# Multi-block transformer: adaptive modulation, attention, convolution, pooling and feed-forward stages

A Trainium2 kernel in Tile, and a series of changes to it. Each change is traced through the code, then its result is given.

Most fp32 products are computed with operands split into a high and a low F32R part: `Stream` loads weights into `wr` tiles on the SP queue, and `wsplit` makes `wh` on ScalarE and `wl` on GpSimd or VectorE. `chunks` accumulates projections into "mm" PSUM banks, one weight unit and one token tile per entry, and a group's closing chunks schedule events that rotate, scale and split the results into "stk", "kst", "qst" and `v` tiles. `main_stream` flattens groups of chunks, delayed events and later transposes into one list of entries, and `weave` interleaves it with the attention slots S, N, T and V of `unit_slots`. Convolution taps advance through `tick` on VectorE beside this list. Tile orders accesses by their data dependencies and by the release of a tag's slots.

## The inputs

The reference program's inputs, by name, type and shape:

~~~text
x: float32 [1, 256, 1024]
c: float32 [1, 1024]
ctx: float32 [1, 256, 1024]
c_ctx: float32 [1024]
ada_w: float32 [2, 1024, 6144]
ada_b: float32 [2, 6144]
ln_g: float32 [2, 2, 1024]
ln_b: float32 [2, 2, 1024]
ev_w_in: float32 [1, 1024, 2304]
ev_w_out: float32 [1, 1024, 1024]
ev_q_gain: float32 [1, 64]
ev_k_gain: float32 [1, 64]
ev_rpb: float32 [1, 8, 15, 31]
od_w_in: float32 [1, 1024, 1280]
od_w_out: float32 [1, 1024, 1024]
od_sink: float32 [1, 16]
ffn_w_up: float32 [2, 1024, 5632]
ffn_conv_w: float32 [2, 3, 5632]
ffn_conv_b: float32 [2, 5632]
ffn_w_down: float32 [2, 2816, 1024]
c_2: float32 [1, 1024]
ctx_2: float32 [1, 256, 1024]
c_ctx_2: float32 [1024]
w_mod_2: float32 [2, 1024, 6144]
b_mod_2: float32 [2, 6144]
g_pre_mix_2: float32 [2, 1024]
g_post_mix_2: float32 [2, 1024]
w_in_2: float32 [2, 1024, 7680]
b_gate_2: float32 [2, 3072]
conv_w_2: float32 [2, 31, 512]
conv_b_2: float32 [2, 512]
conv_ln_g_2: float32 [2, 512]
conv_ln_b_2: float32 [2, 512]
w_conv_out_2: float32 [2, 512, 1024]
lam_q1_2: float32 [2, 64]
lam_k1_2: float32 [2, 64]
lam_q2_2: float32 [2, 64]
lam_k2_2: float32 [2, 64]
subln_g_2: float32 [2, 128]
w_attn_out_2: float32 [2, 1024, 1024]
w_pool_group_2: float32 [2, 4, 128, 128]
pool_scale_2: float32 [2, 512]
w_pool_out_2: float32 [2, 512, 1024]
w_out_2: float32 [2, 1024, 1024]
g_pre_ffn_2: float32 [2, 1024]
g_post_ffn_2: float32 [2, 1024]
w_ffn_in_2: float32 [2, 1024, 5632]
w_ffn_out_2: float32 [2, 2816, 1024]
~~~

## The kernel

This version passes the check below. Parts that the changes do not touch are left out, as marked.

~~~python
import math
from contextlib import ExitStack
import concourse.bass as bass
import concourse.tile as tile
from concourse import mybir
from concourse.masks import make_identity
F32 = mybir.dt.float32
F32R = mybir.dt.float32r
BF16 = mybir.dt.bfloat16
AF = mybir.ActivationFunctionType
ALU = mybir.AluOpType
AX = mybir.AxisListType.X
PSUM = bass.MemoryType.PSUM
P = 128
D = 1024
NFF = 22
ALPHA = 4 ** 0.25
NEG = -1e30
def swap16(ap):
    return ap.rearrange("p n (a b c) -> p n a b c", a=2, b=2)
class Stream:
    LOADS, SPLITS = 4, 2
    def __init__(self, b, pool_l):
        self.b, self.pool_l = b, pool_l
        self.items, self.raw, self.hl = [], {}, {}
    def add(self, ap, n, split=True):
        self.items.append((ap, n, split))
        return len(self.items) - 1
    def get(self, i, ahead=SPLITS):
        for j in range(i, min(i + self.LOADS, len(self.items))):
            if j not in self.raw:
                self.raw[j] = self.b.wload(self.items[j][0], self.items[j][1])
        for j in range(i, min(i + ahead + 1, len(self.items))):
            if j not in self.hl and self.items[j][2]:
                self.hl[j] = self.b.wsplit(self.raw[j], self.items[j][1], self.pool_l)
        return self.hl[i] if self.items[i][2] else self.raw[i]
class Builder:
    def __init__(self, tc, A, out, cut=None):
        self.tc, self.nc, self.A, self.out, self.cut = tc, tc.nc, A, out, cut
        self.uid = 0
    def mark(self, label):
        pass
    def nm(self, s):
        self.uid += 1
        return f"{s}_{self.uid}"
    def pool(self, st, name, space=None, side=None):
        kw = {} if space is None else {"space": space}
        if side is not None:
            kw["side"] = side
        return st.enter_context(self.tc.tile_pool(name=self.nm(name), bufs=1, **kw))
    def setup(self, st):
# ... lines 52 to 58 left out
        self.idn = cp.tile([P, P], F32, name="idn")
        make_identity(nc, self.idn)
        self.idr = cp.tile([P, P], F32R, name="idr")
        nc.vector.tensor_copy(self.idr, self.idn)
        self.idb = cp.tile([P, P], BF16, name="idb")
        nc.vector.tensor_copy(self.idb, self.idn)
        self.mhalf = cp.tile([P, 8], F32, name="mhalf")
# ... lines 66 to 69 left out
        for blk in (1, 2):
            c = cp.tile([P, 8, 2], F32, name=f"c{blk}")
            nc.scalar.dma_start(c, A[f"c{blk}"])
            s = cp.tile([P, 8, 32], F32, name=f"cs{blk}")
# ... lines 74 to 83 left out
    def psum(self, tag, dt=F32):
        pool, bufs = self.ps
        return pool.tile([P, 512], dt, tag=tag, name=self.nm(tag), bufs=bufs[tag])
    def wload(self, ap, n):
        w = self.wp.tile([P, 1024], F32, tag="wr", name=self.nm("wr"), bufs=4)
        self.nc.sync.dma_start(w[:, :n], ap)
        return w
    def wsplit(self, w, n, pool_l=False):
        nc, wp = self.nc, self.wp
        h = wp.tile([P, 1024], F32R, tag="wh", name=self.nm("wh"), bufs=3)
        l = wp.tile([P, 1024], F32R, tag="wl", name=self.nm("wl"), bufs=3)
        nc.scalar.copy(h[:, :n], w[:, :n])
        eng = nc.gpsimd if pool_l else nc.vector
        eng.tensor_tensor(l[:, :n], w[:, :n], h[:, :n], ALU.subtract)
        return h, l
    def wget(self, ap, n, pool_l=False):
        return self.wsplit(self.wload(ap, n), n, pool_l)
    def mm(self, o, s, m, start, stop):
        self.nc.tensor.matmul(o, s, m, start=start, stop=stop, skip_group_check=True)
    def mm3(self, o, sh, sl, mh, ml, start, stop):
        self.mm(o, sh, mh, start, False)
        self.mm(o, sh, ml, False, False)
        self.mm(o, sl, mh, False, stop)
    def ada(self, key, blk, w, b):
        nc = self.nc
        mod = self.cp.tile([P, 6, 2, 8], F32, name=self.nm("mod"))
        self.modT[key] = [mod[:, m] for m in range(6)]
        gd = self.dp.tile([2, 2, 4, 256], F32, name=self.nm("gd"))
# ... lines 112 to 114 left out
        for m in (1, 0, 2, 4, 3, 5):
            st = {}
            def prod(wt, m=m, k=0, st=st):
                if k == 0:
                    st["pa"] = self.psum("ax")
                    bt = self.cp.tile([P, 256], F32, tag="adab", name=self.nm("adab"), bufs=1)
                    bm = b[m * D:(m + 1) * D].rearrange("(j o n) -> j o n", j=4, o=1)
                    for j in range(4):
                        nc.gpsimd.dma_start(bt[32 * j:32 * j + 32, :], bm[j].broadcast_to([32, 256]))
                    st["bt"] = bt
                for j in range(4):
                    nc.tensor.matmul(st["pa"][32 * j:32 * j + 32, 0:256], cs[:, k, :], wt[:, j * 256:(j + 1) * 256],
                                     start=(k == 0), stop=(k == 7), skip_group_check=True, tile_position=(0, 32 * j))
            def bias(_, m=m, st=st):
                sb = self.cp.tile([P, 256], F32, tag="adas", name=self.nm("adas"), bufs=1)
# ... lines 130 to 147 left out
        return items
    def run_ada(self, items, n):
        for _ in range(n):
            if items:
                ap, f = items.pop(0)
                f(None if ap is None else self.wload(ap, D))
    def stream_ada(self, ws, items, n):
        res = []
        for _ in range(n):
# ... lines 157 to 164 left out
    def bcast(self, pool, ap, tag, bufs=1):
        t = pool.tile([P, D], F32, tag=tag, name=self.nm(tag), bufs=bufs)
        self.nc.scalar.dma_start(t, ap.broadcast_to([P, D]))
        return t
    def gate_bc(self, pool, key, which, r, tag):
        row = self.gate[key][which, r].rearrange("j n -> (j n)").rearrange("(o n) -> o n", o=1)
        return self.bcast(pool, row, tag)
    def small(self, shape, tag, bufs=4):
        return self.cp.tile(shape, F32, tag=tag, name=self.nm(tag), bufs=bufs)
# ... lines 174 to 189 left out
    def rstd_rms(self, mv, eps):
# ... lines 191 to 197 left out
        return r
    def AB(self, gT, bT, sh, sc):
        nc = self.nc
        a = self.small([P, 2, 8], "A", 2)
# ... lines 202 to 210 left out
    def new_hT(self):
        self.hH = [self.xp.tile([P, 2, 512], F32R, tag="hH", name=self.nm("hH"), bufs=4) for _ in range(4)]
        self.hL = [self.xp.tile([P, 2, 512], F32R, tag="hL", name=self.nm("hL"), bufs=4) for _ in range(4)]
# ... lines 214 to 220 left out
    def to_hT(self, pool, seg, z, ab):
# ... lines 222 to 224 left out
        for kp in range(4):
# ... lines 226 to 231 left out
            hf = pool.tile([P, 2, 256], F32, tag="hf", name=self.nm("hf"), bufs=2)
# ... lines 233 to 236 left out
    def rhs(self, k, c0, c1):
        return self.hH[k // 2][:, k % 2, c0:c1], self.hL[k // 2][:, k % 2, c0:c1]
    def mmT(self, units, stat, tiles, ncol, lag=0, pool_l=False, pack=False):
        if pack:
            two = [self.psum("mm") for _ in range(len(tiles) // 2)]
# ... lines 242 to 273 left out
        return banks
    def mmF(self, o, w, off, n, rhs):
        h, l = w
        for i in range(n):
            mh, ml = rhs(i)
            c = off + i * P
            self.mm3(o, h[:, c:c + P], l[:, c:c + P], mh, ml, i == 0, i == n - 1)
    def chunks(self, ws, units, stat, tiles, ncol, banks, pack=False):
        nk = sum(len(k) for _, k in units)
        ids = [(ws.add(ap, len(kcs) * ncol), kcs) for ap, kcs in units]
        done = {t: 0 for t in tiles}
        def chunk(ui, i, t):
            if ui == 0:
                if pack:
                    if i % 2 == 0:
                        banks["_"] = self.psum("mm")
                    banks[t] = banks["_"][:, (i % 2) * 256:(i % 2) * 256 + 256]
                else:
                    banks[t] = self.psum("mm")
            wid, kcs = ids[ui]
            h, l = ws.get(wid, 1 if pair and ui == len(units) - 1 and i < len(tiles) - 1 else Stream.SPLITS)
            o = banks[t][:, :ncol]
            for j, k in enumerate(kcs):
                sh, sl = stat(k, t)
                wh, wl = h[:, j * ncol:(j + 1) * ncol], l[:, j * ncol:(j + 1) * ncol]
                self.mm(o, sh, wh, done[t] == 0 and (not pack or i % 2 == 0), False)
                self.mm(o, sh, wl, False, False)
                done[t] += 1
                self.mm(o, sl, wh, False, done[t] == nk)
        n, nt = len(units), len(tiles)
        pair = n == 4
        order = [(u, i) for u in range(n - 2 if pair else n) for i in range(nt)]
        if pair:
            order += [(u, i) for i in range(nt) for u in (n - 2, n - 1)]
        return [[lambda u=u, i=i: chunk(u, i, tiles[i]), i if u == n - 1 else None] for u, i in order]
    def main_stream(self, groups):
        main, ready, pend = [], {}, []
        def later(d, f):
            while len(pend) <= d:
                pend.append([])
            pend[d].append(f)
        def entry(fs):
            def run():
                for f in fs:
                    f()
            main.append(run)
        for g, gr in enumerate(groups):
            flat = gr["rows"]
            extra = list(gr.get("extra", ()))
            ne = len(extra)
            for i, (c, t) in enumerate(flat):
                if t is not None:
                    for d, f in gr["evs"][t]:
                        later(d, f)
                entry([c] + (pend.pop(0) if pend else []))
                while extra and (ne - len(extra)) * len(flat) < ne * (i + 1):
                    entry([extra.pop(0)])
            lead = gr["lead"]
            for i, f in enumerate(gr["trs"]):
                later(lead + i, f)
            ready[g] = len(main) + lead + len(gr["trs"]) + 1 if gr["trs"] else 0
            if g + 1 < len(groups):
                ready[g] += sum(1 for _ in groups[g + 1].get("extra", ())) * (lead + len(gr["trs"])) // max(1, len(groups[g + 1]["rows"]))
        while pend:
            entry(pend.pop(0))
        for g in ready:
            ready[g] = min(ready[g], len(main))
        return main, ready
    def weave(self, main, slots, ready, tick=None):
        def step(i):
            main[i]()
# ... lines 345 to 361 left out
        while i < len(main):
            step(i)
            i += 1
    def unit_slots(self, units):
        n = len(units)
        plan = ((("S", 0), ("Fb", 3)), (("V", 2), ("Fc", 3)), (("N", 0), ("T", 1), ("F2", 3)))
        slots, g = [], 0
        for i in range(n + 3):
            if i < n:
                g = max(g, units[i][0])
            for slot in plan:
                fs = [units[i - d][1][s] for s, d in slot if 0 <= i - d < n and s in units[i - d][1]]
                if fs:
                    def run(fs=fs):
                        for f in fs:
                            f()
                    slots.append((g, run))
        return slots
    def rope(self, pool, o, src, cosT, sinT, n):
        nc = self.nc
        t2 = pool.tile([P, n, 64], F32, tag=f"rope2{n}", name=self.nm("rope2"), bufs=2)
# ... lines 383 to 386 left out
        nc.gpsimd.tensor_tensor(o, o, t2, ALU.add)
    def stack_h(self, q_st, k_st, fq, fk, nk, scale=None):
        nc = self.nc
        if q_st is not None:
            if scale is None:
                nc.scalar.copy(q_st[:, :, 0, :], fq)
            else:
                nc.scalar.mul(q_st[:, :, 0, :], fq, scale)
        if k_st is not None:
            nc.scalar.copy(k_st[:, :, 0:2, :], fk.rearrange("p n (o d) -> p n o d", o=1).broadcast_to([P, nk, 2, 64]))
    def stack_l(self, q_st, k_st, fq, fk, nk, scale=None):
        nc = self.nc
        if q_st is not None:
            if scale is None:
                nc.vector.tensor_tensor(q_st[:, :, 1, :], fq, q_st[:, :, 0, :], ALU.subtract)
            else:
                nc.vector.scalar_tensor_tensor(q_st[:, :, 1, :], fq, scale, q_st[:, :, 0, :], ALU.mult, ALU.subtract)
        if k_st is not None:
            fb = fk.rearrange("p n (o d) -> p n o d", o=1).broadcast_to([P, nk, 2, 64])
            nc.vector.tensor_tensor(k_st[:, :, 2:4, :], fb, k_st[:, :, 0:2, :], ALU.subtract)
    def tr_stack(self, dst, srcs, eng):
        nc = self.nc
        pt = self.psum("ax", F32R)
        n = len(srcs)
        for i, s in enumerate(srcs):
            nc.tensor.transpose(pt[:, i * P:(i + 1) * P], s, self.idr)
        if eng:
            nc.scalar.copy(dst, pt[:, :n * P])
        else:
            nc.vector.tensor_copy(dst, pt[:, :n * P])
    def tr_p(self, pool, srcs):
# ... lines 418 to 421 left out
        H = pool.tile([P, 512], F32R, tag="pth", name=self.nm("pth"), bufs=3)
        L = pool.tile([P, 512], F32R, tag="ptl", name=self.nm("ptl"), bufs=3)
# ... lines 424 to 426 left out
    def exp_p(self, pool, banks, nm, sm):
        ps = []
        for i, b in enumerate(banks):
# ... lines 430 to 432 left out
            else:
                full = pool.tile([P, 512], F32, tag="p", name=self.nm("p"), bufs=6)
# ... lines 435 to 438 left out
    def unit1(self, pool, q, ks, ctx, vs, o, first, last, close, extra=None, sink=None):
# ... lines 440 to 481 left out
        def V():
# ... lines 483 to 486 left out
            for k in range(n):
                H, L = st["pt"][k // 2]
# ... lines 489 to 496 left out
    def vecs(self, name, n, pool=None):
        t = (pool or self.cp).tile([P, n], F32, name=self.nm(name))
        self.nc.scalar.dma_start(t, self.A[name])
        return t
    def b1_start(self):
# ... lines 502 to 507 left out
        with ExitStack() as st:
            pool = self.pool(st, "start")
            xts = []
            for kp in range(4):
                xt = pool.tile([P, 2, 512], F32, name=self.nm("xT"))
                nc.sync.dma_start(xt, A["xT"][kp])
                xts.append(xt)
            for kp in range(4):
                hf = pool.tile([P, 2, 512], F32, tag="hfs", name=self.nm("hfs"), bufs=2)
# ... lines 517 to 525 left out
    def yT_tiles(self, pool, T):
        self.yT = [pool.tile([P, T], F32, name=self.nm("yT")) for _ in range(8)]
    def y_split(self, pool, T):
        self.yH = [pool.tile([P, T], F32R, name=self.nm("yH")) for _ in range(8)]
        self.yL = [pool.tile([P, T], F32R, name=self.nm("yL")) for _ in range(8)]
# ... lines 531 to 533 left out
    def even_mixer(self, pool, ada):
        nc, A = self.nc, self.A
        T = 512
        rc = pool.tile([P, 2, 64], F32, name="rc")
        rs = pool.tile([P, 2, 64], F32, name="rs")
        nc.gpsimd.dma_start(rc, A["rope_c"])
        nc.gpsimd.dma_start(rs, A["rope_s"])
        gq = pool.tile([P, 2, 2, 64], F32, name="gq")
        nc.gpsimd.dma_start(gq, A["qk_gain"].rearrange("(o a) b d -> o a b d", o=1).broadcast_to([P, 2, 2, 64]))
        nc.vector.tensor_scalar(gq[:, 0], gq[:, 0], 0.125, None, ALU.mult)
        gain = pool.tile([P, 5, 64], F32, name="gain5")
        gcos = pool.tile([P, 2, 5, 64], F32, name="gcos5")
        gsin = pool.tile([P, 2, 5, 64], F32, name="gsin5")
# ... lines 547 to 552 left out
        tiles = [0, 1, 2, 3]
        ws = Stream(self, True)
        def group(g):
            isA = g < 2
            nq, nk = (4, 1) if isA else (2, 2)
            banks, G = {}, {}
            rows = self.chunks(ws, [(A["ev_w"][g, u], [2 * u, 2 * u + 1]) for u in range(4)], self.hstat, tiles, 384, banks)
            def begin():
                v = pool.tile([P, 4, 2, 256], F32R, tag="v", name=self.nm("v"), bufs=3)
                if isA:
                    nc.gpsimd.memset(v[:, :, :, 0:64].bitcast(F32), 0.0)
                    nc.gpsimd.memset(v[:, :, :, 128:192].bitcast(F32), 0.0)
                else:
                    nc.gpsimd.memset(v[:, :, :, 64:192].bitcast(F32), 0.0)
                G["v"] = v
            def stack(t):
                stk = pool.tile([P, 768], F32R, tag="stk", name=self.nm("stk"), bufs=4)
                G["q", t] = stk[:, 0:nq * P].rearrange("p (n a d) -> p n a d", a=2, d=64)
                G["k", t] = stk[:, nq * P:768].rearrange("p (n a d) -> p n a d", a=4, d=64)
            def evA(t):
                def e1():
                    if t == 0:
                        begin()
                    src = banks[t][:, 0:320].rearrange("p (n d) -> p n d", d=64)
                    sq = pool.tile([P, 5, 64], F32, tag="sq", name=self.nm("sq"), bufs=2)
                    nc.scalar.activation(sq, src, AF.Square)
                    ss = self.small([P, 5], "ss")
                    nc.vector.reduce_sum(ss, sq, axis=AX)
                    sv = self.small([P, 5], "sv")
                    nc.vector.tensor_scalar(sv, ss, 1.0 / 64, 1e-6, ALU.mult, ALU.add)
                    G["sr", t] = self.small([P, 5], "sr")
                    self.rpow(G["sr", t], sv, 5)
                    nc.scalar.copy(G["v"][:, t, 0, 64:128], banks[t][:, 320:384])
                def e2():
                    src = banks[t][:, 0:320].rearrange("p (n d) -> p n d", d=64)
                    nc.vector.tensor_tensor(G["v"][:, t, 1, 64:128], banks[t][:, 320:384], G["v"][:, t, 0, 64:128], ALU.subtract)
                    tn = pool.tile([P, 5, 64], F32, tag="tn", name=self.nm("tn"), bufs=2)
                    nc.vector.tensor_tensor(tn, src, G["sr", t].rearrange("p (n o) -> p n o", o=1).broadcast_to([P, 5, 64]), ALU.mult)
                    f = pool.tile([P, 5, 64], F32, tag="f", name=self.nm("f"), bufs=2)
                    if t < 2:
                        self.rope(pool, f, tn, gcos[:, t], gsin[:, t], 5)
                    else:
                        nc.gpsimd.tensor_tensor(f, tn, gain, ALU.mult)
                    G["f", t] = f
                def e3():
                    stack(t)
                    f = G["f", t]
                    self.stack_h(G["q", t], G["k", t], f[:, 0:4], f[:, 4:5], 1)
                    self.stack_l(G["q", t], G["k", t], f[:, 0:4], f[:, 4:5], 1)
                return [(0, e1), (2, e2), (4, e3)]
            def evB(t):
                def srcs():
                    b = banks[t]
                    return [b[:, i * P:(i + 1) * P].rearrange("p (n d) -> p n d", d=64) for i in range(3)]
                def vd(i):
                    return G["v"][:, t, i, :].rearrange("p (a d) -> p a d", d=64)[:, 0::3, :]
                def e1():
                    if t == 0:
                        begin()
                    fq, fk, fv = srcs()
                    stack(t)
                    self.stack_h(G["q", t], G["k", t], fq, fk, 2, 0.125)
                    nc.scalar.copy(vd(0), fv)
                def e2():
                    fq, fk, fv = srcs()
                    self.stack_l(G["q", t], G["k", t], fq, fk, 2, 0.125)
                    nc.vector.tensor_tensor(vd(1), fv, vd(0), ALU.subtract)
                return [(0, e1), (1, e2)]
            def tr(key, h, var):
                d = pool.tile([P, T], F32R, tag="sT", name=self.nm("sT"), bufs=12)
                self.tr_stack(d, [G[key, t][:, h, 2 * var:2 * var + 2, :].rearrange("p a d -> p (a d)") for t in tiles], (h + var) % 2)
                G[key + "T", h, var] = d
# ... lines 625 to 648 left out
    def even_unit(self, pool, G, g, hp, hi, seg, o):
# ... lines 650 to 660 left out
        if not isA and seg == 0:
            def extra(S, i):
                self.mm(S[:, 0:256], self.idn, bias["t"][:, i, :], False, False)
        class Keys:
            def __getitem__(s, var):
                return G["kT", 0 if isA else h, var]
        u = self.unit1(pool, lambda i: G["qT", h, 0][:, seg * 256 + i * P:seg * 256 + (i + 1) * P], Keys(), seg == 1, vs, o,
                       hi == 0, hi == 1, close, extra)
        if extra is not None:
            S = u["S"]
            def S2():
                bias["t"] = pool.tile([P, 2, 256], F32, tag="bias", name=self.nm("bias"), bufs=2)
# ... lines 673 to 676 left out
    def odd_mixer(self, pool, ada):
        nc, A = self.nc, self.A
        rc = pool.tile([P, 2, 64], F32, name="rc1")
        rs = pool.tile([P, 2, 64], F32, name="rs1")
        rcq = pool.tile([P, 2, 64], F32, name="rcq1")
        rsq = pool.tile([P, 2, 64], F32, name="rsq1")
# ... lines 683 to 686 left out
        sink = pool.tile([P, 16], F32, name="sink")
        nc.gpsimd.dma_start(sink, A["od_sink"].rearrange("(o n) -> o n", o=1).broadcast_to([P, 16]))
        nsink = pool.tile([P, 16], F32, name="nsink")
        nc.vector.tensor_scalar(nsink, sink, -1.0, None, ALU.mult)
        mk = pool.tile([P, 2, P], F32, name="mk")
        nc.gpsimd.dma_start(mk, A["win_mask"])
        mkb = pool.tile([P, 2, P], BF16, name="mkb")
        nc.vector.tensor_copy(mkb, mk)
        v = pool.tile([P, 4, 2, 2, 192], F32R, name="vod")
        vz = v.rearrange("p t a b (c d) -> p (t a b) c d", d=64)
        nc.gpsimd.memset(vz[:, :, 0::2, :].bitcast(F32), 0.0)
        G = {}
# ... lines 699 to 703 left out
        def ev_kv(t):
            def src(i):
                return kb[t][:, i * P:(i + 1) * P].rearrange("p (n d) -> p n d", d=64)
            def e1():
                G["k", t] = pool.tile([P, 2, 4, 64], F32R, tag="kst1", name=self.nm("kst1"), bufs=4)
                nc.scalar.copy(v[:, t, 0, :, 64:128], src(1))
                if t < 2:
                    G["kf", t] = pool.tile([P, 2, 64], F32, tag="fk1", name=self.nm("fk1"), bufs=2)
                    self.rope(pool, G["kf", t], src(0), bc(rc, t, 2), bc(rs, t, 2), 2)
                else:
                    self.stack_h(None, G["k", t], None, src(0), 2)
            def e2():
                nc.vector.tensor_tensor(v[:, t, 1, :, 64:128], src(1), v[:, t, 0, :, 64:128], ALU.subtract)
                if t < 2:
                    self.stack_h(None, G["k", t], None, G["kf", t], 2)
                else:
                    self.stack_l(None, G["k", t], None, src(0), 2)
            def e3():
                if t < 2:
                    self.stack_l(None, G["k", t], None, G["kf", t], 2)
            return [(0, e1), (1, e2), (2, e3)]
        def trk(h, var):
            d = pool.tile([P, 512], F32R, name=self.nm("kT1"))
# ... lines 727 to 734 left out
        for gg in range(4):
# ... lines 736 to 738 left out
            def ev_q(t, gg=gg, qb=qb):
                def e1():
                    f = pool.tile([P, 4, 64], F32, tag="f1", name=self.nm("f1"), bufs=2)
                    self.rope(pool, f, qb[t].rearrange("p (n d) -> p n d", d=64), bc(rcq, t, 4), bc(rsq, t, 4), 4)
                    G["qf", t] = f
                def e2():
                    G["q", gg, t] = pool.tile([P, 4, 2, 64], F32R, tag="qst1", name=self.nm("qst1"), bufs=4)
                    self.stack_h(G["q", gg, t], None, G["qf", t], None, 0)
                    self.stack_l(G["q", gg, t], None, G["qf", t], None, 0)
                return [(0, e1), (2, e2)]
            def trq(hp, gg=gg):
                qd = pool.tile([P, 2, 256], F32R, tag="qT1", name=self.nm("qT1"), bufs=4)
# ... lines 751 to 755 left out
            for hp in range(2):
                o = {}
                for hi in range(2):
                    h = gg * 4 + 2 * hp + hi
                    class Keys:
                        def __getitem__(s, var, g=g):
                            return G["kT", g, var]
                    def vs(k, hi=hi, g=g):
# ... lines 764 to 774 left out
    def resid1(self, pool, t, half, bank, gate, first):
        nc = self.nc
        c = slice(half * 512, half * 512 + 512)
        tm = pool.tile([P, 512], F32, tag="tm", name=self.nm("tm"), bufs=2)
# ... lines 779 to 784 left out
    def ln1(self, pool, seg, g_bc, b_bc, ab):
        nc = self.nc
        zs = []
        for t in (2 * seg, 2 * seg + 1):
            mv = self.stats(self.x[t])
            r = self.rstd_ln(mv, 1e-5)
            z = pool.tile([P, D], F32, tag="z", name=self.nm("z"), bufs=2)
# ... lines 792 to 798 left out
    def ystat(self, k, t):
        return self.yH[k][:, t * P:(t + 1) * P], self.yL[k][:, t * P:(t + 1) * P]
    def b1_out(self, w, tiles, key, l):
        self.mark(f"out1{l}")
        with ExitStack() as st:
# ... lines 804 to 820 left out
    def ffn(self, blk, l, T, key, ada, finish):
# ... lines 822 to 825 left out
        with ExitStack() as st:
# ... lines 827 to 832 left out
            def conv(bank, c):
                acc = pool.tile([P, 512], F32, tag="acc", name=self.nm("acc"), bufs=3)
# ... lines 835 to 842 left out
            def up_pair(j):
# ... lines 844 to 849 left out
                s = pool.tile([P, 512], F32, tag="sil", name=self.nm("sil"), bufs=2)
# ... lines 851 to 859 left out
                gH[j] = pool.tile([P, T], F32R, tag="gH", name=self.nm("gH"), bufs=nbuf)
                gL[j] = pool.tile([P, T], F32R, tag="gL", name=self.nm("gL"), bufs=nbuf)
# ... lines 862 to 864 left out
            def gstat(k, t):
                return gH[k][:, t * P:(t + 1) * P], gL[k][:, t * P:(t + 1) * P]
            def units(kh, nb):
                res = []
                for u in range(6):
# ... lines 870 to 913 left out
    def rms_hT(self, pool, segs, gT, sh, sc):
        nc = self.nc
        ab = self.AB(gT, None, sh, sc)
        for s in segs:
            zs = []
            for t in (2 * s, 2 * s + 1):
                mv = self.stats(self.x[t])
                r = self.rstd_rms(mv, 1e-6)
                z = pool.tile([P, D], F32, tag="z", name=self.nm("z"), bufs=2)
                nc.vector.tensor_scalar(z, self.x[t], r, None, ALU.mult)
                zs.append(z)
            self.to_hT(pool, s, zs, ab)
    def post2(self, pool, t, y, gg):
# ... lines 927 to 930 left out
        nc.vector.tensor_tensor(self.x[t], self.x[t], y, ALU.add)
    def gg_bc(self, pool, key, which, segs, row):
        nc = self.nc
        gp = self.bcast(pool, row, "gpost")
# ... lines 935 to 940 left out
    def b2_attn(self, pool, l, T, yT, lam, ws, pre, post, taps, rate):
# ... lines 942 to 944 left out
        for nme in ("c", "s"):
            tb[nme] = pool.tile([P, 2, 64], F32, name=self.nm("r" + nme))
# ... lines 947 to 951 left out
        sg2 = pool.tile([P, 1], F32, name=self.nm("sg2"))
# ... lines 953 to 955 left out
        def head(h):
# ... lines 957 to 960 left out
            else:
                if h % 2 == 0:
# ... lines 963 to 965 left out
                    def qev():
                        for t in range(2):
                            qs[t] = pool.tile([P, 256], F32, tag="qf", name=self.nm("qf"), bufs=4)
                            nc.scalar.copy(qs[t], qb[t])
                        c0()
                    r2[0][0] = qev
                    rows = [[c, None] for c, _ in rows]
                    rows += r2
                else:
                    rows = self.chunks(ws, [(A[f"kv{l}"][h, u], [4 * u + i for i in range(4)]) for u in range(2)], self.hstat, tiles, 256, banks, True)
            ko = P if full else 0
            def n64(ap):
                return ap.rearrange("p (n d) -> p n d", d=64)
            def ev(t):
                hasq = full or t < 2
                lat = t < 2
                def begin():
                    if t % 2 == 0:
                        G["v", t // 2] = pool.tile([P, 2, 256], F32R, tag=f"v{t}", name=self.nm("v"), bufs=2 if full else 3)
                    G["k", t] = pool.tile([P, 2, 4, 64], F32R, tag="kst", name=self.nm("kst"), bufs=4)
                    if hasq:
                        G["q", t] = pool.tile([P, 2, 2, 64], F32R, tag="qst", name=self.nm("qst"), bufs=4)
                def e1():
                    begin()
                    b = banks[t]
                    if lat:
                        f = pool.tile([P, 4, 64], F32, tag="f", name=self.nm("f"), bufs=2)
                        G["f", t] = f
                        if full:
                            self.rope(pool, f, n64(b[:, 0:256]), rt("c", t, 4), rt("s", t, 4), 4)
                        else:
                            o = (h % 2) * P
                            self.rope(pool, f[:, 0:2], n64(qs[t][:, o:o + P]), rt("c", t, 2), rt("s", t, 2), 2)
                            self.rope(pool, f[:, 2:4], n64(b[:, 0:P]), rt("c", t, 2), rt("s", t, 2), 2)
                    else:
                        if hasq:
                            self.stack_h(G["q", t], None, n64(b[:, 0:P]), None, 0, 0.125)
                        self.stack_h(None, G["k", t], None, n64(b[:, ko:ko + P]), 2)
                    nc.scalar.copy(G["v", t // 2][:, t % 2, 0:P], b[:, ko + P:ko + 2 * P])
                def e2():
                    b = banks[t]
                    nc.vector.tensor_tensor(G["v", t // 2][:, t % 2, P:2 * P], b[:, ko + P:ko + 2 * P], G["v", t // 2][:, t % 2, 0:P], ALU.subtract)
                    if not lat:
                        if hasq:
                            self.stack_l(G["q", t], None, n64(b[:, 0:P]), None, 0, 0.125)
                        self.stack_l(None, G["k", t], None, n64(b[:, ko:ko + P]), 2)
                def e3():
                    if lat:
                        self.stack_h(G["q", t], G["k", t], G["f", t][:, 0:2], G["f", t][:, 2:4], 2, 0.125)
                def e4():
                    if lat:
                        self.stack_l(G["q", t], G["k", t], G["f", t][:, 0:2], G["f", t][:, 2:4], 2, 0.125)
                return [(0, e1), (1, e2), (2, e3), (3, e4)]
            def tr(key, i, var):
                ts_ = tiles if key == "k" or full else tiles[:2]
                d = pool.tile([P, 512], F32R, tag="sT", name=self.nm("sT"), bufs=10)
                self.tr_stack(d[:, :len(ts_) * P], [G[key, t][:, i, 2 * var:2 * var + 2, :].rearrange("p a d -> p (a d)") for t in ts_], (i + var) % 2)
                G[key + "T", i, var] = d
            trs = [lambda i=i: (tr("k", i, 0), tr("k", i, 1)) for i in range(2)] + [lambda: (tr("q", 0, 0), tr("q", 1, 0))]
            gr = {"rows": rows, "evs": [ev(t) for t in tiles], "trs": trs, "lead": 3}
            us = []
            st = {}
            us += [self.unit2(pool, h, G, t, st, yT, lam, sg2) for t in range(2)]
            if full:
                us.append(self.unit2(pool, h, G, None, {}, yT, lam, sg2))
            return gr, [(h, u) for u in us]
        groups, units = [], []
        for h in range(8):
            gr, un = head(h)
            groups.append(gr)
            units += un
        main, ready = self.main_stream(groups)
        n = len(pre)
        main = pre + main + post(ws)
        due = [0.0]
        def tick(i):
            if i > n:
                due[0] += rate
                while due[0] >= 1:
                    due[0] -= 1
                    next(taps, None)
        with self.tc.manual_schedule():
            self.weave(main, self.unit_slots(units), {g: r + n for g, r in ready.items()}, tick)
    def unit2(self, pool, h, G, t, sh, yT, lam, sg2):
        nc = self.nc
# ... lines 1051 to 1053 left out
        def S():
# ... lines 1055 to 1058 left out
            if not ctx:
# ... lines 1060 to 1067 left out
                for s in range(2):
                    p = pool.tile([P, 512], F32, tag="p", name=self.nm("p"), bufs=5)
# ... lines 1070 to 1072 left out
            else:
# ... lines 1074 to 1086 left out
                for i in range(2):
                    p = pool.tile([P, 512], F32, tag="p", name=self.nm("p"), bufs=5)
# ... lines 1089 to 1109 left out
        def V():
            if ctx or t == 0:
                sh["o"] = self.psum("o")
            H, L = st["pt"]
            for j, i in enumerate(its):
                oo = sh["o"][:, i * 256:(i + 1) * 256]
                nk = 2 if ctx else 4
                for k in range(nk):
                    c = (k * 2 + i) * P if ctx else k * P
                    vk = G["v", 1 if ctx else k // 2][:, k % 2, :]
                    self.mm(oo, H[:, c:c + P], vk, k == 0, False)
                    self.mm(oo, L[:, c:c + P], vk, False, k == nk - 1)
            if not ctx and t == 0:
                return
            ov = sh["o"].rearrange("p (i a d) -> p i a d", i=2, a=2)
            ol = pool.tile([P, 2, P], F32, tag="ol", name=self.nm("ol"), bufs=2)
            nc.scalar.copy(ol, ov[:, :, 1, :])
            os_ = pool.tile([P, 2, P], F32, tag="os", name=self.nm("os"), bufs=2)
# ... lines 1128 to 1152 left out
    def lam_scalar(self, pool, l):
        nc, A = self.nc, self.A
        lam_init = 0.8 - 0.6 * math.exp(-0.3 * l)
        n = pool.tile([P, 1], F32, name=self.nm("nlam"))
        st = ExitStack()
        pool = self.pool(st, "lam")
        t = pool.tile([P, 4, 64], F32, name=self.nm("lamv"))
        nc.scalar.dma_start(t, A["lam"][l:l + 1].broadcast_to([P, 4, 64]))
        pr = pool.tile([P, 2, 64], F32, name=self.nm("lamp"))
        nc.vector.tensor_tensor(pr, t[:, 0::2, :], t[:, 1::2, :], ALU.mult)
        s = pool.tile([P, 2], F32, name=self.nm("lams"))
        nc.vector.reduce_sum(s, pr, axis=AX)
        nc.scalar.activation(s, s, AF.Exp)
        r = pool.tile([P, 1], F32, name=self.nm("lam"))
# ... lines 1167 to 1170 left out
    def conv_pool(self, st, l, T):
        nc = self.nc
        nseg = T // 256
        pool = self.pool(st, "conv", side="right")
        cb = {"pool": pool, "u": []}
        cb["w"] = self.vecs(f"cconv_w{l}", 4 * 31, pool).rearrange("p (c j) -> p c j", j=31)
        cb["b"] = self.vecs(f"cconv_b{l}", 4, pool)
        for c in range(4):
            u = pool.tile([P, nseg, 286], F32, tag="cu", name=self.nm("u"), bufs=5)
            nc.gpsimd.memset(u[:, :, 0:15], 0.0)
            nc.gpsimd.memset(u[:, :, 271:286], 0.0)
            cb["u"].append(u)
        cb["cv"] = []
        return cb
    def glu_items(self, ws, l, cb, s0, s1):
        nc = self.nc
        T = (s1 - s0) * 256
        st = {}
        def prod(c, cc, i):
            o = self.psum("mm")
            self.mmF(o[:, :T], ws.get(i), 0, 8, lambda k: self.rhs(k, s0 * 256, s1 * 256))
            st[cc] = o
        def gate(c):
            sg = cb["pool"].tile([P, s1 - s0, 256], F32, tag="pd", name=self.nm("sg"), bufs=4)
            nc.scalar.activation(sg, st[c + 4][:, :T].rearrange("p (s t) -> p s t", t=256), AF.Sigmoid)
            nc.vector.tensor_tensor(cb["u"][c][:, s0:s1, 15:271], st[c][:, :T].rearrange("p (s t) -> p s t", t=256), sg, ALU.mult)
        res = []
        for c in range(4):
            for cc in (c + 4, c):
                i = ws.add(self.A[f"glu{l}"][cc], 1024)
                res.append(lambda c=c, cc=cc, i=i: prod(c, cc, i))
            res.append(lambda c=c: gate(c))
        return res
    def conv_taps(self, cb, nseg):
        nc = self.nc
        for c in range(4):
            o = cb["pool"].tile([P, nseg, 286], F32, tag="cu", name=self.nm("cv"), bufs=5)[:, :, 0:256]
            cb["cv"].append(o)
            u, w = cb["u"][c], cb["w"]
            nc.vector.tensor_scalar(o, u[:, :, 0:256], w[:, c, 0:1], cb["b"][:, c:c + 1], ALU.mult, ALU.add)
            yield
            for j in range(1, 31):
                nc.vector.scalar_tensor_tensor(o, u[:, :, j:j + 256], w[:, c, j:j + 1], o, ALU.mult, ALU.add)
                yield
    def pool_items(self, ws, l, T, cb):
        nc = self.nc
        nseg = T // 256
        cb["pd"] = []
        def prod(gi, i):
            pd = cb["pool"].tile([P, nseg, 272], F32, tag="pd", name=self.nm("pd"), bufs=4)
            nc.gpsimd.memset(pd[:, :, 0:8], 0.0)
            nc.gpsimd.memset(pd[:, :, 264:272], 0.0)
            o = self.psum("mm")
            self.mmF(o[:, :T], ws.get(i), 0, 8, lambda k: self.rhs(k, 0, T))
            nc.scalar.copy(pd[:, :, 8:264], o[:, :T].rearrange("p (s t) -> p s t", t=256))
            cb["pd"].append(pd)
        return [lambda gi=gi, i=ws.add(self.A[f"wp{l}"][gi], 1024): prod(gi, i) for gi in range(4)]
    def b2_mixer(self, l, T, cb, sc, ws, pre, rate):
        nc, A = self.nc, self.A
        key = f"b2l{l}"
        nseg = T // 256
        tiles = list(range(2 * nseg))
        with ExitStack() as sy:
            yp = self.pool(sy, "ymix", side="right")
            lam = self.lam_scalar(yp, l)
            yT = [yp.tile([P, T], F32, name=self.nm("yT")) for _ in range(8)]
            self.mark(f"attn2{l}")
            taps = self.conv_taps(cb, nseg)
            with ExitStack() as st:
                self.phase(st, *((4, 3, 1) if T == 512 else (3, 4, 1)))
                self.b2_attn(self.pool(st, "att2"), l, T, yT, lam, ws, pre, lambda ws: self.pool_items(ws, l, T, cb), taps, rate)
            with ExitStack() as st:
                self.phase(st, 5, 3)
                mp = self.pool(st, "merge")
                m = [mp.tile([P, T], F32, name=self.nm("m")) for _ in range(8)]
                with ExitStack() as st2:
                    self.b2_branches(st2, mp, l, T, nseg, yT, m, sy, cb, taps)
                sc.close()
                self.mark(f"wout{l}")
                with ExitStack() as st2:
                    pool2 = self.pool(st2, "chain2")
                    gg = self.gg_bc(pool2, key, 0, range(nseg), A["g_post_mix"][l:l + 1])
                    gpre = self.vecs(f"g_pre_ffnT{l}", 8)
                    mH = [pool2.tile([P, T], F32R, name=self.nm("mH")) for _ in range(8)]
                    mL = [pool2.tile([P, T], F32R, name=self.nm("mL")) for _ in range(8)]
                    for c in range(8):
                        self.split(mH[c], mL[c], m[c])
                    ys = [pool2.tile([P, D], F32, name=self.nm("ym")) for _ in tiles]
                    for nb in range(2):
                        banks = self.mmT([(A[f"wo{l}"][nb, u], [2 * u, 2 * u + 1]) for u in range(4)],
                                         lambda k, t: (mH[k][:, t * P:(t + 1) * P], mL[k][:, t * P:(t + 1) * P]), tiles, 512,
                                         lag=2 if nb else 0)
                        for t in tiles:
                            nc.scalar.copy(ys[t][:, nb * 512:nb * 512 + 512], banks[t])
                    self.new_hT()
                    self.mark(f"post{l}")
                    for s in range(nseg):
                        for t in (2 * s, 2 * s + 1):
                            self.post2(pool2, t, ys[t], gg[s])
                        self.rms_hT(pool2, [s], gpre, self.modT[key][3], self.modT[key][4])
    def b2_branches(self, st, mp, l, T, nseg, yT, m, sy, cb, taps):
# ... lines 1272 to 1293 left out
        with ExitStack() as st2:
            ap = self.pool(st2, "atp")
            for h in range(8):
                H, L = self.pg(ap, "aH", T, F32R), self.pg(ap, "aL", T, F32R)
# ... lines 1298 to 1320 left out
    def pg(self, pool, nme, T, dt=F32, bufs=None):
        if bufs is None:
            return pool.tile([P, T], dt, name=self.nm(nme))
        return pool.tile([P, T], dt, tag=nme, name=self.nm(nme), bufs=bufs)
    def b2_pool_branch(self, keep, pool, l, T, nseg, mix, cb):
        nc, A = self.nc, self.A
        psc = self.vecs(f"pool_scale{l}", 4, keep)
        inv = pool.tile([P, 4, 256], F32, name=self.nm("inv"))
# ... lines 1329 to 1331 left out
        def chain(gi):
# ... lines 1333 to 1335 left out
            for i in range(gi + 1):
                nxt = pool.tile([P, nseg, 272], F32, tag="pd2", name=self.nm("pd2"), bufs=2)
# ... lines 1338 to 1348 left out
        def mixing(gi):
            o2 = self.psum("mm")
            self.mm3(o2[:, :T], wg[0][:, gi * P:gi * P + P], wg[1][:, gi * P:gi * P + P], *parts[gi], True, True)
            H, L = self.pg(keep, "mxH", T, F32R), self.pg(keep, "mxL", T, F32R)
# ... lines 1353 to 1356 left out
    def b2_conv_ln(self, keep, pool, l, T, nseg, cv, cc):
# ... lines 1358 to 1362 left out
        for s in range(nseg):
            zc = []
            for i in range(2):
# ... lines 1366 to 1373 left out
                z = pool.tile([P, 512], F32, tag="zc", name=self.nm("zc"), bufs=2)
                nc.vector.tensor_scalar(z, pt, mv[:, 0:1], r, ALU.subtract, ALU.mult)
                zc.append(z)
            for cp in range(2):
# ... lines 1378 to 1383 left out
                for kk in range(2):
                    c = 2 * cp + kk
                    sl = pool.tile([P, 256], F32, tag="csl", name=self.nm("csl"), bufs=2)
# ... lines 1387 to 1389 left out
    def b2_ffn(self, l, T, ada, last):
# ... lines 1391 to 1393 left out
        def finish(pool):
            gg = self.gg_bc(pool, key, 1, segs, A["g_post_ffn"][l:l + 1])
            ys = [pool.tile([P, D], F32, name=self.nm("yf")) for _ in range(2 * len(segs))]
# ... lines 1397 to 1416 left out
    def dump(self):
        for t in range(4):
            self.nc.sync.dma_start(self.out[t * P:(t + 1) * P, :], self.x[t])
    def build(self, start=0):
        nc, A, cut = self.nc, self.A, self.cut
        with ExitStack() as st:
# ... lines 1423 to 1425 left out
            with ExitStack() as s1:
# ... lines 1427 to 1438 left out
                for t in range(4):
                    self.x.append(xpool.tile([P, D], F32, name=f"x{t}"))
# ... lines 1441 to 1475 left out
            cb = self.conv_pool(sc, 0, 512)
            ws = Stream(self, True)
            with ExitStack() as s1:
                self.phase(s1, 4, 4)
                pool = self.pool(s1, "b2s")
                gpre = self.vecs("g_pre_mixT0", 8)
                self.rms_hT(pool, [1, 0], gpre, self.modT["b2l0"][0], self.modT["b2l0"][1])
            self.b2_mixer(0, 512, cb, sc, ws, self.glu_items(ws, 0, cb, 0, 2), 0.5)
# ... lines 1484 to 1489 left out
            if cut == 5:
                return self.dump()
            sc = ExitStack()
            cb = self.conv_pool(sc, 1, 256)
            ws = Stream(self, True)
            self.b2_mixer(1, 256, cb, sc, ws, self.glu_items(ws, 1, cb, 0, 1), 0.8)
            if cut == 6:
                return self.dump()
            with ExitStack() as s2:
                self.phase(s2, 6, 2)
                self.b2_ffn(1, 256, none, True)
def _host(i):
    import numpy as np
# ... lines 1503 to 1602 left out
def kernel(**inputs):
# ... lines 1604 to 1608 left out
    A = {k[3:]: nc.dram_tensor(k, v.shape, mybir.dt.from_np(v.dtype), kind="ExternalInput").ap() for k, v in arrays.items()}
    out = nc.dram_tensor("out_x", (256, D), F32, kind="ExternalOutput").ap()
# ... lines 1611 to 1615 left out
~~~

## The check

Each version is built for the chip and then run in the instruction-level simulator with its race detector on. The run must end, and the outputs must be finite and agree with the reference within bounds. A version can fail by a data race (a PSUM bank conflict among them), a semaphore race, a deadlock, NaN or inf, wrong values, a read of memory that it has not written, or a refusal by the build. The simulator fills memory that was never written with NaN and refuses most reads of bytes that still belong to an earlier tile. Tile gives a tile its slot at its first write; tiles of one tag take their slots in the order in which the code first writes them, while other ready work may be reordered; a deadlock over slots is found when the kernel is built.

## Change 1, to the kernel above

This one passes the check and is taken as given; some later changes start from it.

~~~diff
--- before.py
+++ after.py
@@ -26,11 +26,11 @@
     def add(self, ap, n, split=True):
         self.items.append((ap, n, split))
         return len(self.items) - 1
-    def get(self, i, ahead=SPLITS):
+    def get(self, i):
         for j in range(i, min(i + self.LOADS, len(self.items))):
             if j not in self.raw:
                 self.raw[j] = self.b.wload(self.items[j][0], self.items[j][1])
-        for j in range(i, min(i + ahead + 1, len(self.items))):
+        for j in range(i, min(i + self.SPLITS + 1, len(self.items))):
             if j not in self.hl and self.items[j][2]:
                 self.hl[j] = self.b.wsplit(self.raw[j], self.items[j][1], self.pool_l)
         return self.hl[i] if self.items[i][2] else self.raw[i]
@@ -291,7 +291,7 @@
                 else:
                     banks[t] = self.psum("mm")
             wid, kcs = ids[ui]
-            h, l = ws.get(wid, 1 if pair and ui == len(units) - 1 and i < len(tiles) - 1 else Stream.SPLITS)
+            h, l = ws.get(wid)
             o = banks[t][:, :ncol]
             for j, k in enumerate(kcs):
                 sh, sl = stat(k, t)
@@ -300,12 +300,7 @@
                 self.mm(o, sh, wl, False, False)
                 done[t] += 1
                 self.mm(o, sl, wh, False, done[t] == nk)
-        n, nt = len(units), len(tiles)
-        pair = n == 4
-        order = [(u, i) for u in range(n - 2 if pair else n) for i in range(nt)]
-        if pair:
-            order += [(u, i) for i in range(nt) for u in (n - 2, n - 1)]
-        return [[lambda u=u, i=i: chunk(u, i, tiles[i]), i if u == n - 1 else None] for u, i in order]
+        return [[(lambda ui=ui, i=i, t=t: chunk(ui, i, t)) for i, t in enumerate(tiles)] for ui in range(len(units))]
     def main_stream(self, groups):
         main, ready, pend = [], {}, []
         def later(d, f):
@@ -318,11 +313,13 @@
                     f()
             main.append(run)
         for g, gr in enumerate(groups):
-            flat = gr["rows"]
+            flat = [c for r in gr["rows"] for c in r]
+            nt = len(gr["evs"])
             extra = list(gr.get("extra", ()))
             ne = len(extra)
-            for i, (c, t) in enumerate(flat):
-                if t is not None:
+            for i, c in enumerate(flat):
+                t = i - (len(flat) - nt)
+                if t >= 0:
                     for d, f in gr["evs"][t]:
                         later(d, f)
                 entry([c] + (pend.pop(0) if pend else []))
@@ -333,7 +330,7 @@
                 later(lead + i, f)
             ready[g] = len(main) + lead + len(gr["trs"]) + 1 if gr["trs"] else 0
             if g + 1 < len(groups):
-                ready[g] += sum(1 for _ in groups[g + 1].get("extra", ())) * (lead + len(gr["trs"])) // max(1, len(groups[g + 1]["rows"]))
+                ready[g] += sum(1 for _ in groups[g + 1].get("extra", ())) * (lead + len(gr["trs"])) // max(1, sum(len(r) for r in groups[g + 1]["rows"]))
         while pend:
             entry(pend.pop(0))
         for g in ready:
@@ -557,22 +554,23 @@
             nq, nk = (4, 1) if isA else (2, 2)
             banks, G = {}, {}
             rows = self.chunks(ws, [(A["ev_w"][g, u], [2 * u, 2 * u + 1]) for u in range(4)], self.hstat, tiles, 384, banks)
+            first = rows[-1][0]
             def begin():
-                v = pool.tile([P, 4, 2, 256], F32R, tag="v", name=self.nm("v"), bufs=3)
+                v = pool.tile([P, 4, 2, 256], F32R, tag="v", name=self.nm("v"), bufs=2)
                 if isA:
                     nc.gpsimd.memset(v[:, :, :, 0:64].bitcast(F32), 0.0)
                     nc.gpsimd.memset(v[:, :, :, 128:192].bitcast(F32), 0.0)
                 else:
                     nc.gpsimd.memset(v[:, :, :, 64:192].bitcast(F32), 0.0)
                 G["v"] = v
+                first()
+            rows[-1][0] = begin
             def stack(t):
                 stk = pool.tile([P, 768], F32R, tag="stk", name=self.nm("stk"), bufs=4)
                 G["q", t] = stk[:, 0:nq * P].rearrange("p (n a d) -> p n a d", a=2, d=64)
                 G["k", t] = stk[:, nq * P:768].rearrange("p (n a d) -> p n a d", a=4, d=64)
             def evA(t):
                 def e1():
-                    if t == 0:
-                        begin()
                     src = banks[t][:, 0:320].rearrange("p (n d) -> p n d", d=64)
                     sq = pool.tile([P, 5, 64], F32, tag="sq", name=self.nm("sq"), bufs=2)
                     nc.scalar.activation(sq, src, AF.Square)
@@ -607,8 +605,6 @@
                 def vd(i):
                     return G["v"][:, t, i, :].rearrange("p (a d) -> p a d", d=64)[:, 0::3, :]
                 def e1():
-                    if t == 0:
-                        begin()
                     fq, fk, fv = srcs()
                     stack(t)
                     self.stack_h(G["q", t], G["k", t], fq, fk, 2, 0.125)
@@ -969,7 +965,6 @@
                             nc.scalar.copy(qs[t], qb[t])
                         c0()
                     r2[0][0] = qev
-                    rows = [[c, None] for c, _ in rows]
                     rows += r2
                 else:
                     rows = self.chunks(ws, [(A[f"kv{l}"][h, u], [4 * u + i for i in range(4)]) for u in range(2)], self.hstat, tiles, 256, banks, True)
~~~

## Change 2, on top of change 1

This one passes the check and is taken as given; a later change starts from it.

~~~diff
--- before.py
+++ after.py
@@ -975,8 +975,8 @@
                 hasq = full or t < 2
                 lat = t < 2
                 def begin():
-                    if t % 2 == 0:
-                        G["v", t // 2] = pool.tile([P, 2, 256], F32R, tag=f"v{t}", name=self.nm("v"), bufs=2 if full else 3)
+                    if t == 0:
+                        G["v"] = pool.tile([P, 4, 256], F32R, tag="v", name=self.nm("v"), bufs=2 if full else 3)
                     G["k", t] = pool.tile([P, 2, 4, 64], F32R, tag="kst", name=self.nm("kst"), bufs=4)
                     if hasq:
                         G["q", t] = pool.tile([P, 2, 2, 64], F32R, tag="qst", name=self.nm("qst"), bufs=4)
@@ -996,21 +996,20 @@
                         if hasq:
                             self.stack_h(G["q", t], None, n64(b[:, 0:P]), None, 0, 0.125)
                         self.stack_h(None, G["k", t], None, n64(b[:, ko:ko + P]), 2)
-                    nc.scalar.copy(G["v", t // 2][:, t % 2, 0:P], b[:, ko + P:ko + 2 * P])
+                    nc.scalar.copy(G["v"][:, t, 0:P], b[:, ko + P:ko + 2 * P])
                 def e2():
                     b = banks[t]
-                    nc.vector.tensor_tensor(G["v", t // 2][:, t % 2, P:2 * P], b[:, ko + P:ko + 2 * P], G["v", t // 2][:, t % 2, 0:P], ALU.subtract)
-                    if not lat:
+                    nc.vector.tensor_tensor(G["v"][:, t, P:2 * P], b[:, ko + P:ko + 2 * P], G["v"][:, t, 0:P], ALU.subtract)
+                    if lat:
+                        self.stack_h(G["q", t], G["k", t], G["f", t][:, 0:2], G["f", t][:, 2:4], 2, 0.125)
+                    else:
                         if hasq:
                             self.stack_l(G["q", t], None, n64(b[:, 0:P]), None, 0, 0.125)
                         self.stack_l(None, G["k", t], None, n64(b[:, ko:ko + P]), 2)
                 def e3():
                     if lat:
-                        self.stack_h(G["q", t], G["k", t], G["f", t][:, 0:2], G["f", t][:, 2:4], 2, 0.125)
-                def e4():
-                    if lat:
                         self.stack_l(G["q", t], G["k", t], G["f", t][:, 0:2], G["f", t][:, 2:4], 2, 0.125)
-                return [(0, e1), (1, e2), (2, e3), (3, e4)]
+                return [(0, e1), (1, e2), (2, e3)]
             def tr(key, i, var):
                 ts_ = tiles if key == "k" or full else tiles[:2]
                 d = pool.tile([P, 512], F32R, tag="sT", name=self.nm("sT"), bufs=10)
@@ -1111,7 +1110,7 @@
                 nk = 2 if ctx else 4
                 for k in range(nk):
                     c = (k * 2 + i) * P if ctx else k * P
-                    vk = G["v", 1 if ctx else k // 2][:, k % 2, :]
+                    vk = G["v"][:, 2 + k if ctx else k, :]
                     self.mm(oo, H[:, c:c + P], vk, k == 0, False)
                     self.mm(oo, L[:, c:c + P], vk, False, k == nk - 1)
             if not ctx and t == 0:
~~~

## Change 3, on top of change 1

~~~diff
--- before.py
+++ after.py
@@ -1006,11 +1006,8 @@
                         self.stack_l(None, G["k", t], None, n64(b[:, ko:ko + P]), 2)
                 def e3():
                     if lat:
-                        self.stack_h(G["q", t], G["k", t], G["f", t][:, 0:2], G["f", t][:, 2:4], 2, 0.125)
-                def e4():
-                    if lat:
                         self.stack_l(G["q", t], G["k", t], G["f", t][:, 0:2], G["f", t][:, 2:4], 2, 0.125)
-                return [(0, e1), (1, e2), (2, e3), (3, e4)]
+                return [(0, e1), (1, e2), (2, e3)]
             def tr(key, i, var):
                 ts_ = tiles if key == "k" or full else tiles[:2]
                 d = pool.tile([P, 512], F32R, tag="sT", name=self.nm("sT"), bufs=10)
~~~

The change removes `e4` and leaves latent tiles with `stack_l` at delay 2, in the place where `e3` called `stack_h`. Two things are to be checked: whether the high parts of `G["q", t]` and `G["k", t]` are written for latent tiles before `stack_l` and `tr_stack` read them, and whether the transposes at `lead` 3 follow the last stack write of every tile.

A tile is latent when `lat = t < 2`. For it, `e1` runs `rope` into `f` and copies into `v`; both `stack_h` calls of `e1` stand under `else`. `e2` touches the stacks only under `if not lat`. `e3` now calls `stack_l` alone, so no line writes `q_st[:, :, 0, :]` or `k_st[:, :, 0:2, :]` for tiles 0 and 1.

The first instruction of `stack_l` is `nc.vector.scalar_tensor_tensor(q_st[:, :, 1, :], fq, scale, q_st[:, :, 0, :], ALU.mult, ALU.subtract)`. Its output is the first write of `G["q", 0]`, which gives the "qst" tile its slot, and its second tensor input is the unwritten half of that slot. Those bytes still belong to an earlier tile. The same fault in `k_st` comes second, because the `q_st` branch stands first. A chip would subtract stale bytes and transpose them too.

The transposes are placed well. With tile 3 closing at entry L, tile 1's `e3` runs at L, tile 3's `e2` at L+1, and `lead` 3 puts the first `tr` at L+4. The run stops earlier, at the read of the "qst" tile in head 0.

Verdict: it reads memory that it has not written, or goes out of bounds.

Result: the version read memory that it had not written, or went out of bounds.

~~~text
RuntimeError: Attempt to read data for sbuf tensor qst_2362_11483 (id: 1912) accessed memory that's potentially conflicting with
  - lng_1732_8313 (line 166, 
~~~

## Change 4, to the kernel above

This one passes the check and is taken as given; some later changes start from it.

~~~diff
--- before.py
+++ after.py
@@ -30,7 +30,7 @@
         for j in range(i, min(i + self.LOADS, len(self.items))):
             if j not in self.raw:
                 self.raw[j] = self.b.wload(self.items[j][0], self.items[j][1])
-        for j in range(i, min(i + ahead + 1, len(self.items))):
+        for j in range(i, min(i + self.SPLITS + 1, len(self.items))):
             if j not in self.hl and self.items[j][2]:
                 self.hl[j] = self.b.wsplit(self.raw[j], self.items[j][1], self.pool_l)
         return self.hl[i] if self.items[i][2] else self.raw[i]
@@ -291,7 +291,7 @@
                 else:
                     banks[t] = self.psum("mm")
             wid, kcs = ids[ui]
-            h, l = ws.get(wid, 1 if pair and ui == len(units) - 1 and i < len(tiles) - 1 else Stream.SPLITS)
+            h, l = ws.get(wid)
             o = banks[t][:, :ncol]
             for j, k in enumerate(kcs):
                 sh, sl = stat(k, t)
@@ -316,6 +316,7 @@
             def run():
                 for f in fs:
                     f()
+            run.light = len(fs) == 1
             main.append(run)
         for g, gr in enumerate(groups):
             flat = gr["rows"]
@@ -1019,7 +1020,7 @@
             def tr(key, i, var):
                 ts_ = tiles if key == "k" or full else tiles[:2]
                 d = pool.tile([P, 512], F32R, tag="sT", name=self.nm("sT"), bufs=10)
-                self.tr_stack(d[:, :len(ts_) * P], [G[key, t][:, i, 2 * var:2 * var + 2, :].rearrange("p a d -> p (a d)") for t in ts_], (i + var) % 2)
+                self.tr_stack(d[:, :len(ts_) * P], [G[key, t][:, i, 2 * var:2 * var + 2, :].rearrange("p a d -> p (a d)") for t in ts_], 1)
                 G[key + "T", i, var] = d
             trs = [lambda i=i: (tr("k", i, 0), tr("k", i, 1)) for i in range(2)] + [lambda: (tr("q", 0, 0), tr("q", 1, 0))]
             gr = {"rows": rows, "evs": [ev(t) for t in tiles], "trs": trs, "lead": 3}
@@ -1039,7 +1040,7 @@
         main = pre + main + post(ws)
         due = [0.0]
         def tick(i):
-            if i > n:
+            if i > n and getattr(main[i], "light", True):
                 due[0] += rate
                 while due[0] >= 1:
                     due[0] -= 1
~~~

## Change 5, on top of change 4

~~~diff
--- before.py
+++ after.py
@@ -30,7 +30,7 @@
         for j in range(i, min(i + self.LOADS, len(self.items))):
             if j not in self.raw:
                 self.raw[j] = self.b.wload(self.items[j][0], self.items[j][1])
-        for j in range(i, min(i + self.SPLITS + 1, len(self.items))):
+        for j in range(i, min(i + ahead + 1, len(self.items))):
             if j not in self.hl and self.items[j][2]:
                 self.hl[j] = self.b.wsplit(self.raw[j], self.items[j][1], self.pool_l)
         return self.hl[i] if self.items[i][2] else self.raw[i]
@@ -278,6 +278,19 @@
             mh, ml = rhs(i)
             c = off + i * P
             self.mm3(o, h[:, c:c + P], l[:, c:c + P], mh, ml, i == 0, i == n - 1)
+    def mmF_items(self, ws, ap, rhs, T, done):
+        i = ws.add(ap, 1024)
+        st = {}
+        def part(j):
+            if j == 0:
+                st["o"] = self.psum("mm")
+            h, l = ws.get(i)
+            for k in (2 * j, 2 * j + 1):
+                mh, ml = rhs(k)
+                self.mm3(st["o"][:, :T], h[:, k * P:k * P + P], l[:, k * P:k * P + P], mh, ml, k == 0, k == 7)
+            if j == 3:
+                done(st["o"][:, :T])
+        return [lambda j=j: part(j) for j in range(4)]
     def chunks(self, ws, units, stat, tiles, ncol, banks, pack=False):
         nk = sum(len(k) for _, k in units)
         ids = [(ws.add(ap, len(kcs) * ncol), kcs) for ap, kcs in units]
@@ -291,7 +304,7 @@
                 else:
                     banks[t] = self.psum("mm")
             wid, kcs = ids[ui]
-            h, l = ws.get(wid)
+            h, l = ws.get(wid, 1 if pair and ui == len(units) - 1 and i < len(tiles) - 1 else Stream.SPLITS)
             o = banks[t][:, :ncol]
             for j, k in enumerate(kcs):
                 sh, sl = stat(k, t)
@@ -1187,20 +1200,18 @@
         nc = self.nc
         T = (s1 - s0) * 256
         st = {}
-        def prod(c, cc, i):
-            o = self.psum("mm")
-            self.mmF(o[:, :T], ws.get(i), 0, 8, lambda k: self.rhs(k, s0 * 256, s1 * 256))
+        def done(c, cc, o):
             st[cc] = o
-        def gate(c):
+            if cc != c:
+                return
             sg = cb["pool"].tile([P, s1 - s0, 256], F32, tag="pd", name=self.nm("sg"), bufs=4)
-            nc.scalar.activation(sg, st[c + 4][:, :T].rearrange("p (s t) -> p s t", t=256), AF.Sigmoid)
-            nc.vector.tensor_tensor(cb["u"][c][:, s0:s1, 15:271], st[c][:, :T].rearrange("p (s t) -> p s t", t=256), sg, ALU.mult)
+            nc.scalar.activation(sg, st[c + 4].rearrange("p (s t) -> p s t", t=256), AF.Sigmoid)
+            nc.vector.tensor_tensor(cb["u"][c][:, s0:s1, 15:271], o.rearrange("p (s t) -> p s t", t=256), sg, ALU.mult)
         res = []
         for c in range(4):
             for cc in (c + 4, c):
-                i = ws.add(self.A[f"glu{l}"][cc], 1024)
-                res.append(lambda c=c, cc=cc, i=i: prod(c, cc, i))
-            res.append(lambda c=c: gate(c))
+                res += self.mmF_items(ws, self.A[f"glu{l}"][cc], lambda k: self.rhs(k, s0 * 256, s1 * 256), T,
+                                      lambda o, c=c, cc=cc: done(c, cc, o))
         return res
     def conv_taps(self, cb, nseg):
         nc = self.nc
@@ -1217,15 +1228,13 @@
         nc = self.nc
         nseg = T // 256
         cb["pd"] = []
-        def prod(gi, i):
+        def done(o):
             pd = cb["pool"].tile([P, nseg, 272], F32, tag="pd", name=self.nm("pd"), bufs=4)
             nc.gpsimd.memset(pd[:, :, 0:8], 0.0)
             nc.gpsimd.memset(pd[:, :, 264:272], 0.0)
-            o = self.psum("mm")
-            self.mmF(o[:, :T], ws.get(i), 0, 8, lambda k: self.rhs(k, 0, T))
-            nc.scalar.copy(pd[:, :, 8:264], o[:, :T].rearrange("p (s t) -> p s t", t=256))
+            nc.scalar.copy(pd[:, :, 8:264], o.rearrange("p (s t) -> p s t", t=256))
             cb["pd"].append(pd)
-        return [lambda gi=gi, i=ws.add(self.A[f"wp{l}"][gi], 1024): prod(gi, i) for gi in range(4)]
+        return [f for gi in range(4) for f in self.mmF_items(ws, self.A[f"wp{l}"][gi], lambda k: self.rhs(k, 0, T), T, done)]
     def b2_mixer(self, l, T, cb, sc, ws, pre, rate):
         nc, A = self.nc, self.A
         key = f"b2l{l}"
@@ -1481,7 +1490,7 @@
                 pool = self.pool(s1, "b2s")
                 gpre = self.vecs("g_pre_mixT0", 8)
                 self.rms_hT(pool, [1, 0], gpre, self.modT["b2l0"][0], self.modT["b2l0"][1])
-            self.b2_mixer(0, 512, cb, sc, ws, self.glu_items(ws, 0, cb, 0, 2), 0.5)
+            self.b2_mixer(0, 512, cb, sc, ws, self.glu_items(ws, 0, cb, 0, 2), 1.0)
             if cut == 4:
                 return self.dump()
             a3 = self.ada("b2l1", 2, A["w_mod"][1], A["b_mod"][1])
@@ -1493,7 +1502,7 @@
             sc = ExitStack()
             cb = self.conv_pool(sc, 1, 256)
             ws = Stream(self, True)
-            self.b2_mixer(1, 256, cb, sc, ws, self.glu_items(ws, 1, cb, 0, 1), 0.8)
+            self.b2_mixer(1, 256, cb, sc, ws, self.glu_items(ws, 1, cb, 0, 1), 1.5)
             if cut == 6:
                 return self.dump()
             with ExitStack() as s2:
~~~

The change restores `ahead`, divides each GLU and pool product into four entries through `mmF_items`, folds the gate into `done`, and raises `rate`. Two things are to be checked: whether `wh` and `wl` of an item stay held through its four parts while `get` splits further items, and whether each `st["o"]` bank keeps its sum until `done` reads it, within the "mm" slots.

Each part calls `ws.get(i)` with the default `ahead` of 2. Part 0 splits up to item i+2, and parts 1 to 3 find all three items in `self.hl`: three `wh` and three `wl`, which is `bufs=3`. Item i+3 is split when part 0 of item i+1 calls `get`, and the 24 matmuls that read item i stand earlier in the code. In `chunks`, the argument 1 keeps the second item after unit 3 unsplit until the last tile, when unit 2's reads are all issued. Every such slot wait points at matmuls already issued.

`st["o"]` is `[P, 512]` F32, 2 KiB per partition, one bank. Only `k == 0` carries `start`, and the Trainium skill's PSUM page says that such a matmul clears written-bits in its own bank alone, so entries between the parts leave the sum intact. `done` reads it in part 3, after `k == 7`; the bank of a GLU pair's first product is read in part 3 of its second.

A GLU pair keeps two banks live, the number `prod` and `gate` hold in the version it starts from; a pool product keeps one. Taps wait for `i > n`, and `n` is now 32, past every GLU `done`, so the higher `rate` reads no `u` tile before it is written.

Verdict: it passes the check.

Result: the version passed the check.

## Change 6, on top of change 2

~~~diff
--- before.py
+++ after.py
@@ -1000,16 +1000,17 @@
                 def e2():
                     b = banks[t]
                     nc.vector.tensor_tensor(G["v"][:, t, P:2 * P], b[:, ko + P:ko + 2 * P], G["v"][:, t, 0:P], ALU.subtract)
-                    if lat:
-                        self.stack_h(G["q", t], G["k", t], G["f", t][:, 0:2], G["f", t][:, 2:4], 2, 0.125)
-                    else:
+                    if not lat:
                         if hasq:
                             self.stack_l(G["q", t], None, n64(b[:, 0:P]), None, 0, 0.125)
                         self.stack_l(None, G["k", t], None, n64(b[:, ko:ko + P]), 2)
                 def e3():
                     if lat:
+                        self.stack_h(G["q", t], G["k", t], G["f", t][:, 0:2], G["f", t][:, 2:4], 2, 0.125)
+                def e4():
+                    if lat:
                         self.stack_l(G["q", t], G["k", t], G["f", t][:, 0:2], G["f", t][:, 2:4], 2, 0.125)
-                return [(0, e1), (1, e2), (2, e3)]
+                return [(0, e1), (1, e2), (2, e3), (3, e4)]
             def tr(key, i, var):
                 ts_ = tiles if key == "k" or full else tiles[:2]
                 d = pool.tile([P, 512], F32R, tag="sT", name=self.nm("sT"), bufs=10)
~~~

The change moves the latent tiles' `stack_h` back from `e2` to `e3` and their `stack_l` to a new `e4` at delay 3, keeping the joined `G["v"]`. Two things are to be checked: whether both stack writes of every latent tile precede the `tr_stack` reads placed by `lead` 3, and whether the "kst", "qst" and "f" slots suffice for the order of first writes and the longer lifetimes.

The closing chunks of tiles 0 to 3 are the last four entries of `flat`, L-3 to L. Only tiles 0 and 1 are latent: their `e3` runs at L-1 and L, their `e4` at L and L+1. The context tiles finish with `e2` at L and L+1. `later(lead + i, f)` is called after entry L, so the two k transposes fall at L+4 and L+5 and the q transposes at L+6. Every stack write precedes them by at least three entries.

A head first-writes four "kst" tiles in the order 0, 2, 1, 3, since tile 0's `e3` was queued for entry L-1 before tile 2's `e1`. It writes two "qst" tiles, or four when `full`, and two "f" tiles. The tags have 4, 4 and 2 slots.

The next head adds at least two units of four chunks, so its L is at least L+8. Its first stack write comes no earlier than L+7, after the reads at L+6. Its first "f" write comes no earlier than L+5, after the last `e4` at L+1. Each slot wait points at instructions already issued, so no circle forms.

Verdict: it passes the check.

Result: the version passed the check.

## Change 7, on top of change 4

~~~diff
--- before.py
+++ after.py
@@ -30,7 +30,7 @@
         for j in range(i, min(i + self.LOADS, len(self.items))):
             if j not in self.raw:
                 self.raw[j] = self.b.wload(self.items[j][0], self.items[j][1])
-        for j in range(i, min(i + self.SPLITS + 1, len(self.items))):
+        for j in range(i, min(i + ahead + 1, len(self.items))):
             if j not in self.hl and self.items[j][2]:
                 self.hl[j] = self.b.wsplit(self.raw[j], self.items[j][1], self.pool_l)
         return self.hl[i] if self.items[i][2] else self.raw[i]
@@ -291,7 +291,7 @@
                 else:
                     banks[t] = self.psum("mm")
             wid, kcs = ids[ui]
-            h, l = ws.get(wid)
+            h, l = ws.get(wid, 1 if pair and ui == len(units) - 1 and i < len(tiles) - 1 else Stream.SPLITS)
             o = banks[t][:, :ncol]
             for j, k in enumerate(kcs):
                 sh, sl = stat(k, t)
~~~

The change makes `get` use `ahead` again and has `chunks` pass 1 in the last paired unit for all tiles but the last. Two things are to be checked: whether the split items with reads still to come never exceed the three `wh` and `wl` slots, and whether every item's `wsplit` is issued before the chunk or product that reads it, across group boundaries too.

Number a group's four units 0 to 3 and the next group's 4, 5, 6, where these follow directly in the stream. `order` runs units 0 and 1 over all tiles, then `(2, 0), (3, 0), (2, 1), (3, 1)` and so on. The first chunk of unit 2 calls `get` with `ahead` 2 and splits item 4 into the slot of item 1, whose four chunks are over. Items 2, 3 and 4 now fill the three `wh` and three `wl` slots. `(3, 0)` to `(3, 2)` pass 1, which reaches item 4 and splits nothing more. `(3, 3)` passes `Stream.SPLITS` and splits item 5 into the slot of item 2, whose last chunk `(2, 3)` is the chunk before. Unpaired units and products finish item i before `get(i + 1)` splits item i+3.

The split loop starts at `i` whatever `ahead` is, so `get` never returns an item marked `split` whose `wsplit` has not been issued. Across the boundary, where the next group's units follow directly in the stream, item 4 was split at `(2, 0)` and item 5 at `(3, 3)`; the next group's first chunk splits item 6 into the slot of item 3, finished one chunk earlier. Every wait for a slot points at matmuls earlier in the code.

Verdict: it passes the check.

Result: the version passed the check.
